# A change to a kernel

A Trainium2 kernel in raw Bass. Each change is traced through the code before it is run; then its result is given, and at the end why.

## The inputs

From the reference program:

~~~python
D_MODEL = 1024
BATCH = 1
SEQ = 512
DEPTH = 2
CHUNK = 64
Q_BLOCK = 128
HEAD_DIM = 64
N_HEADS_DIFF = 4
DIFF_V_DIM = 2 * HEAD_DIM
N_HEADS_SB = 8
N_HEADS_FOX = 8
W_DIFF = N_HEADS_DIFF * DIFF_V_DIM
W_SB = N_HEADS_SB * HEAD_DIM
W_FOX = N_HEADS_FOX * HEAD_DIM
D_MIX = W_DIFF + W_SB + W_FOX
ROT_DIM = HEAD_DIM // 4
ROPE_THETA = 500000.0
NORM_EPS = 1e-6
IN_SPLITS = [W_DIFF, W_DIFF, W_DIFF, W_DIFF,
             W_SB, W_SB, W_SB, W_SB,
             W_FOX, W_FOX, W_FOX, W_FOX,
             N_HEADS_FOX]
D_IN = sum(IN_SPLITS)
GRID_W = 64
CTX_LEN = 256
N_MIXERS = 4
EPS = 1e-6
NEG_INF = -1e30
F32 = jnp.float32
HY_ORDER = 2
HY_SHORT = 3
HY_EMB = 33
HY_FFN = 64
HY_FAST_DECAY = 0.3
HY_SLOW_DECAY = 1.5
HY_TARGET = 1e-2
HY_SHIFT = 0.05
SW_HQ = 16
SW_HKV = 4
SW_REP = SW_HQ // SW_HKV
SW_HD = 64
SW_WINDOW = 128
SW_BLOCK = SW_WINDOW
ROPE_BASE = 10000.0
GD_H = 8
GD_DK = 128
GD_DV = 128
GD_QK = GD_H * GD_DK
GD_V = GD_H * GD_DV
GD_CONV = 3
GD_CHUNK = 64
def setup_inputs(seed=0):
    out = dict(first_inputs(seed))
    for name, value in second_inputs(seed + 1).items():
        if name != "x":
            out[name + "_2"] = value
    return out
def setup_inputs(seed=0):
    import zlib
    import numpy as np
    out = dict(_drawn_inputs(seed))
    spreads = {}
    factors = {'diff_subln': 3.566,
     'ctx_2': 4.753,
     'ada_b_2': 3.944,
     'norm1_w_2': 8.0,
     'norm2_w_2': 39.707,
     'final_norm_w_2': 8.675,
     'hy_b_in_2': 7.938,
     'hy_short_b_2': 7.566,
     'hy_ffn_b1_2': 5.915,
     'hy_ffn_b2_2': 4.331,
     'hy_sin_freq_2': 8.0,
     'hy_b_out_2': 64.0,
     'sw_sink_2': 8.0}
    for name, (base, spread) in spreads.items():
        noise = np.random.default_rng([zlib.crc32(name.encode()), seed]).standard_normal(out[name].shape)
        drawn = base * np.exp(spread * noise) if base else spread * noise
        out[name] = jnp.asarray(drawn.astype(out[name].dtype))
    for name, factor in factors.items():
        out[name] = (out[name] * factor).astype(out[name].dtype)
    return out
~~~

## The kernel

This version passes the check below. Parts that the changes do not touch are left out, as marked.

~~~python
from contextlib import ExitStack
import math
import numpy as np
import concourse.bass as bass
from concourse import mybir
F32 = mybir.dt.float32
BF16 = mybir.dt.bfloat16
ALU = mybir.AluOpType
ACT = mybir.ActivationFunctionType
AX_X = mybir.AxisListType.X
P = 128
D = 1024
KD = D // P
T = 512
TC = 256
DEPTH = 2
# ... lines 17 to 23 left out
WSLOTS = 6
XSLOTS = 9
WCH = 2048
# ... lines 27 to 29 left out
    at = 0
# ... lines 31 to 34 left out
N_LV = _cols(LAYER_COLS, [("g_pre", KD), ("g_post", KD), ("subln", 1), ("lam_vec", 4), ("f_bias", 1),
                          ("lam_init", 1), ("one_minus", 1), ("ada_b", 48)])
N_GV = _cols(GLOBAL_COLS, [("c", 2 * KD), ("pick", 2), ("norm1", 2 * KD), ("norm2", 2 * KD), ("final", KD),
# ... lines 38 to 40 left out
def shape_constants():
# ... lines 42 to 49 left out
    rc, rs = np.ones((64, T), np.float32), np.zeros((64, T), np.float32)
# ... lines 51 to 68 left out
    for n, L in (("l", T), ("c", TC)):
        half = L // 2
        even, odd, t, s = 2 * np.arange(half), 2 * np.arange(half) + 1, np.arange(half), np.arange(half + 1)
        turn = lambda f, x: 2 * np.pi * ((x[:, None] * f[None, :]) % (4 * L)) / (4 * L)
# ... lines 73 to 80 left out
        tt = np.linspace(0.0, 1.0, L, dtype=np.float32)[:, None]
# ... lines 82 to 94 left out
    def __init__(self, at=0):
        self.at = at
# ... lines 97 to 100 left out
class Sems(dict):
# ... lines 102 to 105 left out
    def __getitem__(self, name):
        turn = self.sets[self.phase % 2]
        return turn[name] if name in turn else super().__getitem__(name)
class Engine:
# ... lines 110 to 112 left out
        self.last = None
        sems.phase = 0
    def mark(self, sem=None):
        sem = sem or f"{self.name}_step"
        self.counts[sem] = self.counts.get(sem, 0) + 1
        self.last = (self.sems[sem], self.counts[sem])
        return self.sems[sem]
def end_phase(A):
    if A.last:
        A.e.wait_ge(*A.last)
    if A.sems.phase:
        A.e.wait_ge(A.sems["cleared"], A.sems.phase)
    A.e.sem_inc(A.sems["arrived"], 1)
    A.sems.phase += 1
    A.e.wait_ge(A.sems["arrived"], 3 * A.sems.phase)
    A.counts = {}
    A.last = None
# ... lines 130 to 145 left out
def build(nc, a, out):
    with ExitStack() as ctx:
        S = Sems()
        S["arrived"] = ctx.enter_context(nc.semaphore("arrived"))
        S["cleared"] = ctx.enter_context(nc.semaphore("cleared"))
        for i in range(WSLOTS + XSLOTS):
            S[f"w_in{i}"] = ctx.enter_context(nc.semaphore(f"w_in{i}"))
        S["w_used"] = ctx.enter_context(nc.semaphore("w_used"))
        S["ff_in"] = ctx.enter_context(nc.semaphore("ff_in"))
        S["stored"] = ctx.enter_context(nc.semaphore("stored"))
        for turn, sems in zip("ab", S.sets):
# ... lines 157 to 161 left out
        XT_, CT_, HT_, W_ = total.take(KD * T), total.take(KD * TC), total.take(KD * (T + TC)), total.take(WSLOTS * WCH)
        ID_, ON_, GV_, LV_, LS_, MOD_ = (total.take(P), total.take(P), total.take(N_GV), total.take(N_LV),
                                         total.take(DEPTH * N_LV), total.take(2 * 96))
        MISC_ = total.take(96)
# ... lines 166 to 170 left out
        ps = ctx.enter_context(nc.psum_tensor("ps", [P, 8, 512], F32))
        def v(at, *dims, p=P, p0=0):
            n = int(np.prod(dims))
            x = M[p0:p0 + p, at:at + n]
            if len(dims) == 2:
                x = x.rearrange("p (a b) -> p a b", b=dims[1])
            if len(dims) == 3:
                x = x.rearrange("p (a b c) -> p a b c", b=dims[1], c=dims[2])
            return x
        XT, CT, HT = v(XT_, KD, T), v(CT_, KD, TC), v(HT_, KD, T + TC)
# ... lines 181 to 186 left out
        Wc = [v(W_ + i * WCH, KD, 512) if i % 2 == 0 else None for i in range(WSLOTS)]
        Wr = [v(W_ + i * WCH, 4, 1024) if i % 2 == 0 else None for i in range(WSLOTS)]
        IDENT, ONES = v(ID_, P), v(ON_, P)
        MISC = v(MISC_, 96)
# ... lines 191 to 194 left out
        def gv(name, i=0, n=1, p=P):
            at = GV_ + GLOBAL_COLS[name][0] + i
            return M[0:p, at:at + n]
# ... lines 198 to 200 left out
        def mod(layer, which, k, side):
            at = MOD_ + layer * 96 + (which * KD + k) * 2 + side
            return M[:, at:at + 1]
# ... lines 204 to 206 left out
        mm = nc.tensor.matmul
        tr = nc.tensor.transpose
        act = nc.scalar.activation
        tt, ts, stt = nc.vector.tensor_tensor, nc.vector.tensor_scalar, nc.vector.scalar_tensor_tensor
        class Stream:
            def __init__(self, e):
                self.e, self.n = e, 0
            def load(self, src):
                s = PLACE[self.n]
                if FREED[self.n]:
                    self.e.wait_ge(S["w_used"], FREED[self.n])
                if OPENED[self.n]:
                    self.e.wait_ge(S["arrived"], 3 * OPENED[self.n])
                self.e.dma_start(v(SLOT_AT[s], WCH), src).then_inc(S[f"w_in{s}"], 16)
                self.n += 1
            def get_half(self, extra=0):
                n = self.n + extra
                self.e.wait_ge(S[f"w_in{PLACE[n]}"], LANDED[n])
                return PLACE[n]
# ... lines 226 to 228 left out
                return s
            def next(self, halves=2):
                self.n += halves
            def done(self, pe, halves=2):
                self.e.wait_ge(*pe.last)
                self.e.sem_inc(S["w_used"], halves)
# ... lines 235 to 242 stand in the diff
        FIRST_OPEN = PHASES_TO_SWA - 4
        PLACE = [n % WSLOTS for n in range(BEFORE_FIRST)]
        PLACE += [FIRST_RING[m % len(FIRST_RING)] for m in range(12 * N_EXP)]
        BEFORE_LAST = len(PLACE) + 6 + 4
        PLACE += [FIRST_RING[m % WSLOTS] for m in range(6 + 4)]
        LAST_RING = [FIRST_RING[(10 + i) % WSLOTS] for i in range(WSLOTS)] + list(range(WSLOTS, WSLOTS + XSLOTS))
        PLACE += [LAST_RING[m % len(LAST_RING)] for m in range(12 * N_EXP)]
        OPENED = [None] * len(PLACE)
        for s_ in range(WSLOTS, WSLOTS + XSLOTS):
            for begin, phase_ in ((BEFORE_FIRST, FIRST_OPEN), (BEFORE_LAST, SLOT_OPEN[s_])):
                here = [n for n in range(begin, begin + 12 * N_EXP) if PLACE[n] == s_]
                if here:
                    OPENED[here[0]] = phase_
        LANDED, FREED, seen = [], [], {}
        for n, s_ in enumerate(PLACE):
# ... lines 258 to 261 left out
        def act_setup(A):
# ... lines 263 to 265 left out
            for dst, src in loads:
                e.dma_start(dst, src).then_inc(S["const_in"], 16)
            e.wait_ge(S["const_in"], 16 * len(loads))
            e.wait_ge(S["a_ready"], 1)
            act(SC[:, :, 0:2], gv("c", 0, 16).rearrange("p (k s) -> p k s", s=2), ACT.Silu).then_inc(A.mark(), 1)
# ... lines 271 to 295 left out
        def pe_sums(bank, x, start, stop, at=0):
# ... lines 297 to 302 left out
        def pe_spread(A, rs, n, banks, at=0):
# ... lines 304 to 308 left out
        def spread(banks, at=0):
# ... lines 310 to 312 left out
        def pe_norm(A, sq, rs, n, bank, turn, banks=None):
# ... lines 314 to 348 left out
        SMALL = MISC[:, 32:96]
# ... lines 350 to 537 left out
        def pe_attn(A):
            for s in range(len(UN) + LAG):
# ... lines 540 to 555 left out
                if s >= LAG:
                    u = s - LAG
                    kind, pair, i = UN[u]
                    done = u - 1 if kind == 0 else u
# ... lines 560 to 562 left out
                    lo = 512 - (i + 1) * P if kind == 1 else 0
                    for c in range(1 if kind == 0 else 2):
                        bank = 4 + (u % 2 if kind == 0 else c)
# ... lines 566 to 617 left out
        def dve_attn(A):
# ... lines 619 to 622 left out
                    nc.vector.tensor_copy(QT[:, pair, :], ps[:, 6 + hh % 2, :]).then_inc(A.mark("o_out"), 1)
# ... lines 624 to 629 left out
            for s in range(len(UN) + LAG + 1):
# ... lines 631 to 638 left out
                if 1 <= s <= len(UN):
# ... lines 640 to 643 left out
                    sums = SMALL[:, 32 + 2 * (u % 4):34 + 2 * (u % 4)]
# ... lines 645 to 654 left out
                    else:
                        p0, p1 = pset[:, 0, 0:kw], pset[:, 1, 0:kw]
# ... lines 657 to 771 left out
        def act_mod_norm(A, n, sq, rs, layer, which, turn, bank=7):
            L, X, H = side(n)
# ... lines 774 to 777 left out
        def dve_mod_norm(A, n, sq, rs, layer, which, norm, turn, banks):
            L, X, H = side(n)
# ... lines 780 to 782 left out
            stt(g, sc, 1.0, gv(norm, layer * KD, KD), ALU.add, ALU.mult).then_inc(A.mark(), 1)
            dve_invert(A, rs, turn)
            A.e.wait_ge(S["spread"], turn)
# ... lines 786 to 790 left out
        U3_, FWD_, INV_, ALT_ = ym.take(24 * 512), ym.take(4 * 2 * 256), ym.take(4 * 2 * 257), ym.take(257)
        KS_, HE_, H2_, HR_ = ym.take(4096), ym.take(4096), ym.take(513), ym.take(513)
        W3_, FB_ = ym.take(512), ym.take(512)
        assert ym.at <= AR_END, ym.at
        FB = v(FB_, 512, p=1)
        UNITS = [(0, 0), (1, 0), (0, 1), (1, 1)]
        HEP, HEM, HOM, HOP = 2, 3, 1, 0
        FILTER_OF = (HEP, HEM, HOM, HOP)
        DATA_OF = (0, 1, 1, 0)
        class Hy:
            def __init__(s, n):
                s.n = n
                s.L = L = (T, TC)[n]
                s.H = L // 2
# ... lines 805 to 811 stand in the diff
                s.HE = v(HE_, 4, s.ne * 512).rearrange("p a (t n) -> p a t n", n=512)
                s.H2, s.HR = v(H2_, L + 1), v(HR_, L + 1)
                other = (HT_, HT_ + 2048)[n]
                s.KS = [v(KS_, 4 * s.ne, 512), v(other, 4 * s.ne, 512)]
                s.Q_ = (HT_ + KD * T, HT_)[n]
                s.Q = v(s.Q_, 4, 512)
# ... lines 818 to 841 stand in the diff
            for m in range(4):
                A.e.wait_ge(S["filter_full"], done + m + 1)
                tt(y.HE[:, m, j, :], ps[:, bank + m, :], w[:, m, :], ALU.mult).then_inc(A.mark("filter_used"), 1)
            if j == 0:
                A.e.wait_ge(*A.last)
                tt(y.HE[0:1, 0, 0, :], y.HE[0:1, 0, 0, :], FB, ALU.add).then_inc(A.mark(biased), 1)
        def dve_filter_fold(A, y, j, half):
            ra, rb, rc, rd = (y.HE[:, m, j, :] for m in range(4))
            x0, x1 = y.Q[:, 0, :], y.Q[:, 1, :]
            A.e.wait_ge(*A.last)
            if half == 0:
                tt(x0, ra, rb, ALU.add).then_inc(A.mark(), 1)
                tt(x1, ra, rb, ALU.subtract).then_inc(A.mark(), 1)
                A.e.wait_ge(*A.last)
                tt(ra, rc, rd, ALU.add).then_inc(A.mark(), 1)
                tt(rb, rc, rd, ALU.subtract).then_inc(A.mark(), 1)
            else:
                tt(rc, x0, ra, ALU.add).then_inc(A.mark(), 1)
                tt(rd, x0, ra, ALU.subtract).then_inc(A.mark(), 1)
                A.e.wait_ge(*A.last)
                tt(ra, x1, rb, ALU.add).then_inc(A.mark(), 1)
                tt(rb, x1, rb, ALU.subtract).then_inc(A.mark("filter_folded"), 1)
        def act_hy_a(A, y):
            e = A.e
            L = y.L
            pairs = [(v(FWD_, 4 * y.ne * y.H), a[f"k_fwd_{y.tag}"]), (v(INV_, 4 * y.ne * (y.H + 1)), a[f"k_inv_{y.tag}"]),
                     (y.ALT, a[f"k_alt_{y.tag}"]),
                     (v(HR_, L, p=33), a[f"k_pos_{y.tag}"]), (v(FB_, 64, p=33), a["hy_ffn_w1_2"]),
                     (v(FB_ + 64, P, p=64), a["hy_ffn_w2_2"])]
            for dst, src in pairs:
                e.dma_start(dst, src).then_inc(S["const_in"], 16)
            act_mod_norm(A, y.n, v(KS_, KD, L), v(y.Q_, L), 0, 0, 1)
            for r in range(2):
                A.e.wait_ge(S["b_ready"], r + 1)
                act(v(H2_, L, p=(64, P)[r]), v(y.Q_, L, p=(64, P)[r]), ACT.Sin).then_inc(A.mark("c_ready"), 1)
            for j in range(24):
                A.e.wait_ge(S["psum_full"], j + 1)
                if j >= 2:
                    A.e.wait_ge(S["dve_out"], j - 1)
                if j == 0:
                    A.e.wait_ge(S["d_ready"], 1)
                act(y.UT[j % 2][:, 1:L + 1], ps[:, j % 4, 0:L], ACT.Identity, bias=gv("hy_b_in", j)).then_inc(A.mark("act_out"), 1)
# ... lines 884 to 890 stand in the diff
            pe_norm(A, v(KS_, KD, L), v(y.Q_, L), L, 7, 1, y.norm_banks)
            A.e.wait_ge(S["const_in"], 16 * 6)
            mm(ps[0:64, 6, 0:L], v(FB_, 64, p=33), v(HR_, L, p=33), start=True, stop=True).then_inc(A.mark("e_ready"), 1)
            _, _, H = side(y.n)
            for j in range(24):
                if j % 4 == 0:
                    s = st.get()
                if j >= 4:
                    A.e.wait_ge(S["act_out"], j - 3)
                for k in range(KD):
                    if j == 0:
                        A.e.wait_ge(S["h_ready"], k + 1)
                    m = mm(ps[:, j % 4, 0:L], Wc[s][:, k, (j % 4) * P:(j % 4 + 1) * P], H[:, k, :],
                           start=(k == 0), stop=(k == KD - 1))
                    if k == 0 and j % 4 == 0 and j:
                        m.then_inc(S["w_used"], 2)
                m.then_inc(A.mark("psum_full"), 1)
                if j == 1:
                    A.e.wait_ge(S["c_ready"], 1)
                    mm(ps[:, 5, 0:L], v(FB_ + 64, P, p=64), v(H2_, L, p=64), start=True, stop=True).then_inc(A.mark("e_ready"), 1)
                for t in range(y.ne):
                    if j == FILTER_AT[t]:
                        if t == 0:
                            A.e.wait_ge(S["const_in"], 16 * 9)
                            A.e.wait_ge(S["i_ready"], 1)
                        for m in range(4):
                            if t:
                                A.e.wait_ge(S["filter_used"], m + 1)
                            pe_filter(A, y, t, m, 4 + m)
                if j == 23:
                    st.done(A)
                elif j % 4 == 3:
                    st.next()
            end_phase(A)
        FILTER_AT = (17, 19)
        MAGIC = 1.5 * 2.0 ** 23
        PI2_HI = 6.28125
        PI2_LO = TWO_PI - PI2_HI
        PI_IN = 3.1415925
# ... lines 930 to 935 stand in the diff
                x, n = v(y.Q_, L, p=rows), v(y.Q_ + 512, L, p=rows)
                src = ps[0:rows, 6 - r, 0:L]
                ts(x, src, gv("ffn_b1" if r == 0 else "ffn_b2", p=rows), gv("freq", r, p=rows), ALU.add, ALU.mult).then_inc(A.mark(), 1)
                A.e.wait_ge(*A.last)
                ts(n, x, 1 / TWO_PI, MAGIC, ALU.mult, ALU.add).then_inc(A.mark(), 1)
                A.e.wait_ge(*A.last)
                ts(n, n, -MAGIC, None, ALU.add).then_inc(A.mark(), 1)
# ... lines 943 to 947 left out
                ts(x, x, PI_IN, -PI_IN, ALU.min, ALU.max).then_inc(A.mark("b_ready"), 1)
                A.e.wait_ge(S["c_ready"], r + 1)
# ... lines 950 to 953 left out
            for u in y.UT:
                nc.vector.memset(u[:, 0:1], 0.0).then_inc(A.mark(), 1)
                nc.vector.memset(u[:, L + 1:L + 2], 0.0).then_inc(A.mark("d_ready" if u is y.UT[1] else None), 1)
            for j in range(24):
                u, o = y.UT[j % 2], y.U3[:, j, :]
                A.e.wait_ge(S["act_out"], j + 1)
                ts(o, u[:, 1:L + 1], gv("hy_sw", 24 + j), gv("hy_sb", j), ALU.mult, ALU.add).then_inc(A.mark(), 1)
                A.e.wait_ge(*A.last)
                stt(o, u[:, 0:L], gv("hy_sw", j), o, ALU.mult, ALU.add).then_inc(A.mark(), 1)
# ... lines 963 to 970 left out
        LAST = len(UNITS) - 1
        def pe_hy_b(A, y, st):
            ne = y.ne
            def spectrum(n):
                A.e.wait_ge(S["filter_folded"], ne * n)
                A.e.sem_inc(S["w_used"], ne)
                st.n += ne
                if n:
                    A.e.wait_ge(S["turned_out"], 2 * ne * n)
                for i in range(4 * ne):
                    kind, g = i // ne, i % ne
                    if i >= 4:
                        A.e.wait_ge(S["act_out"], 4 * ne * n + i - 3)
                    for t in range(ne):
                        m = mm(ps[:, i % 4, :], y.FWD[:, kind, t, g * P:(g + 1) * P], y.HE[:, FILTER_OF[kind], t, :],
                               start=(t == 0), stop=(t == ne - 1))
                    m.then_inc(A.mark("psum_full"), 1)
            def filters(n):
                A.e.wait_ge(S["filter_in"], 48 * n)
                A.e.wait_ge(S["act_out"], 4 * ne * n)
                for j in range(ne):
                    for m in range(4):
                        if j:
                            A.e.wait_ge(S["filter_used"], 4 * (ne * (n - 1) + j - 1) + m + 1)
                        pe_filter(A, y, j, m, m)
            def turn(n):
                A.e.wait_ge(S["data_folded"], n + 1)
                if n < LAST:
                    A.e.wait_ge(S["filter_used"], 4 * ne * (n + 1))
                else:
                    A.e.wait_ge(S["act_out"], 4 * ne * (n + 1))
                for j in range(2 * ne):
                    for b in range(4):
                        m = tr(ps[:, j, b * P:(b + 1) * P], y.FOLD[:, j // ne, b, j % ne * P:(j % ne + 1) * P], IDENT)
                    m.then_inc(A.mark("turned"), 1)
            def data(n):
                c, o = UNITS[n]
                A.e.wait_ge(S["turned_out"], 2 * ne * (n + 1))
                if n:
                    A.e.wait_ge(S["o_out"], 4 * n)
                for i in range(2 * ne):
                    if i >= 2:
                        A.e.wait_ge(S["product_read"], 2 * ne * n + i - 1)
                    for part in range(2):
                        kind = 2 * part + i // ne
                        g = i % ne
                        for t in range(ne):
                            m = mm(ps[:, 4 + 2 * (i % 2) + part, :], y.FWD[:, kind, t, g * P:(g + 1) * P],
                                   y.natural(c)[:, DATA_OF[kind] * ne + t, :], start=(t == 0), stop=(t == ne - 1))
                    m.then_inc(A.mark("c_ready"), 1)
            def inverse(n):
                KS = y.KS[n % 2]
                for b in range(4):
                    bank = 4 + 2 * (b % 2)
                    cols = slice(b * P, (b + 1) * P)
                    sums = [ps[:, bank, 0:y.H + 1], ps[:, bank + 1, 0:y.H + 1]]
                    if b == 0:
                        A.e.wait_ge(S["product_read"], 2 * ne * (n + 1) - 1)
                    if b >= 2:
                        A.e.wait_ge(S["o_out"], 4 * n + b - 1)
                    for i in range(2 * ne):
                        if b == 0:
                            A.e.wait_ge(S["d_ready"], 2 * ne * n + i + 1)
                        kind, g = i // ne, i % ne
                        mm(sums[kind], KS[:, i, cols], y.INV[:, kind, g, :], start=(i == 0), stop=(i == 2 * ne - 1))
                        m = mm(sums[1 - kind], KS[:, 2 * ne + i, cols], y.INV[:, 2 + kind, g, :],
                               start=(i == 0), stop=(i == 2 * ne - 1))
                        if i == 0:
                            mm(sums[0], KS[0:1, 2 * ne, cols], y.ALT, start=False, stop=False)
                    m.then_inc(A.mark("o_full"), 1)
# ... lines 1041 to 1052 left out
        def act_hy_b(A, y):
            ne = y.ne
            load_filter_out(A.e, S["filter_in"], 1)
            for n in range(-1, LAST + 1):
                if n < LAST:
                    KS = y.KS[(n + 1) % 2]
                    if n >= 1:
                        A.e.wait_ge(S["o_full"], 4 * n)
                    for i in range(4 * ne):
                        A.e.wait_ge(S["psum_full"], 4 * ne * (n + 1) + i + 1)
                        act(KS[:, i, :], ps[:, i % 4, :], ACT.Copy,
                            scale=gv("dft_" + y.tag, 0 if i in (0, 2 * ne) else 1)).then_inc(A.mark("act_out"), 1)
# ... lines 1065 to 1080 left out
        def dve_hy_b(A, y):
            ne, L, H = y.ne, y.L, y.H
            def products(n):
                KS = y.KS[n % 2]
                q = [y.Q[:, i, :] for i in range(4)]
                A.e.wait_ge(S["act_out"], 4 * ne * (n + 1))
                for i in range(2 * ne):
                    A.e.wait_ge(S["c_ready"], 2 * ne * n + i + 1)
                    bank = 4 + 2 * (i % 2)
                    ur, ui = ps[:, bank, :], ps[:, bank + 1, :]
                    kr, ki = KS[:, i, :], KS[:, 2 * ne + i, :]
                    tt(q[0], ur, kr, ALU.mult).then_inc(A.mark(), 1)
                    tt(q[1], ui, ki, ALU.mult).then_inc(A.mark(), 1)
                    tt(q[2], ur, ki, ALU.mult).then_inc(A.mark(), 1)
                    tt(q[3], ui, kr, ALU.mult).then_inc(A.mark("product_read"), 1)
                    A.e.wait_ge(*A.last)
                    tt(kr, q[0], q[1], ALU.subtract).then_inc(A.mark(), 1)
                    if i == 0:
                        tt(ki, q[2], q[3], ALU.add).then_inc(A.mark(), 1)
                        A.e.wait_ge(*A.last)
                        nc.vector.tensor_copy(kr[0:1], q[0][0:1]).then_inc(A.mark(), 1)
                        ts(ki[0:1], q[1][0:1], -1.0, None, ALU.mult).then_inc(A.mark("d_ready"), 1)
                    else:
                        tt(ki, q[2], q[3], ALU.add).then_inc(A.mark("d_ready"), 1)
                    A.e.wait_ge(*A.last)
            def fold(n):
                c = UNITS[n][0]
                for b in range(4):
                    u = y.U3[:, 4 * c + b, :]
                    tt(y.FOLD[:, 0, b, :], u[:, 0:H], u[:, H:L][:, ::-1], ALU.add).then_inc(A.mark(), 1)
                    tt(y.FOLD[:, 1, b, :], u[:, 0:H], u[:, H:L][:, ::-1], ALU.subtract)\
                        .then_inc(A.mark("data_folded" if b == 3 else None), 1)
            def filters(n):
                A.e.wait_ge(S["psum_full"], 4 * ne * n)
                for j in range(ne):
                    dve_filter(A, y, n, j, 4 * (ne * (n - 1) + j), 0, "b_ready")
            def gate(n, b):
                c, o = UNITS[n]
                z = y.U3[:, 4 * c + b, :]
                pa, pb = ps[:, 4 + 2 * (b % 2), 0:H + 1], y.Q[:, 2 + b % 2, 0:H + 1]
                A.e.wait_ge(S["copied"], 4 * n + b + 1)
                tt(z[:, 0:H], pa[:, 1:H + 1], pb[:, 1:H + 1], ALU.add).then_inc(A.mark(), 1)
                tt(z[:, H:L][:, ::-1], pa[:, 0:H], pb[:, 0:H], ALU.subtract).then_inc(A.mark("o_out"), 1)
                A.e.wait_ge(*A.last)
                tt(z, z, y.U3[:, 8 * (o + 1) + 4 * c + b, :], ALU.mult).then_inc(A.mark(), 1)
            for n in range(-1, LAST + 1):
                if n >= 0:
                    products(n)
                if n < LAST:
                    fold(n + 1)
                if n + 2 <= LAST:
                    filters(n + 2)
                if n < 0:
                    A.e.wait_ge(S["turned"], 2 * ne)
                for b in range(4):
                    if n >= 0:
                        gate(n, b)
                    if n + 2 <= LAST and b < 2 * ne:
# ... lines 1139 to 1144 stand in the diff
                    s = st.get()
                for k in range(KD):
                    m = mm(ps[:, b, 0:L], Wc[s][:, k, (b % 4) * P:(b % 4 + 1) * P], src[:, k, :],
                           start=(k == 0), stop=(k == KD - 1))
                    if k == 0 and b == 4:
                        m.then_inc(S["w_used"], 2)
                m.then_inc(A.mark("psum_full"), 1)
                if b == 3:
                    st.next()
            st.done(A)
            end_phase(A)
        def dve_proj_out(A, n, tmp, layer, bias):
            L, X, _ = side(n)
            for b in range(KD):
                A.e.wait_ge(S["psum_full"], b + 1)
                g = mod(layer, 2, b, n)
                if bias:
                    ts(tmp, ps[:, b, 0:L], gv(bias, b), g, ALU.add, ALU.mult).then_inc(A.mark(), 1)
                    A.e.wait_ge(*A.last)
                    tt(X[:, b, :], X[:, b, :], tmp, ALU.add).then_inc(A.mark(), 1)
                    A.e.wait_ge(*A.last)
                else:
                    stt(X[:, b, :], ps[:, b, 0:L], g, X[:, b, :], ALU.mult, ALU.add).then_inc(A.mark(), 1)
            end_phase(A)
# ... lines 1169 to 1181 left out
        GROUP = 4
# ... lines 1183 to 1251 left out
        def act_load_gate(A, m_):
            e = A.e
            e.dma_start(m_.RTR, a["router"][m_.layer].rearrange("p (k n) -> p k n", n=32)).then_inc(S["const_in"], 16)
            e.dma_start(m_.IO, a["k_iota"]).then_inc(S["const_in"], 16)
            e.wait_ge(S["const_in"], 32)
        def act_moe_a(A, m_):
# ... lines 1258 to 1266 left out
            for z, n in enumerate(m_.sides):
                L, _, t0 = m_.side(n)[0:3]
                A.e.wait_ge(S["maxima"], z + 1)
                for t in range(L // P):
                    act(m_.AFF[:, t0 + t, :], m_.AFF[:, t0 + t, :], ACT.Exp,
                               bias=MISC[:, 48 + t0 + t:49 + t0 + t], accum_out=MISC[:, 56 + t0 + t:57 + t0 + t]).then_inc(A.mark(), 1)
# ... lines 1273 to 1275 left out
        def pe_moe_a(A, m_):
            for z, n in enumerate(m_.sides):
                L, _, H = side(n)
                pe_norm(A, m_.SQ(L), m_.RS(L), L, 7, z + 1, GATE_BANKS[z])
            for z, n in enumerate(m_.sides):
                L, _, H = side(n)
# ... lines 1282 to 1287 left out
            for z, n in enumerate(m_.sides):
                L, _, _ = side(n)
# ... lines 1290 to 1318 left out
        def pe_moe_b(A, m_):
# ... lines 1320 to 1325 left out
            for z, n in enumerate(m_.sides):
                H = side(n)[2]
# ... lines 1328 to 1404 left out
        def pe_aux(A, m_, spot):
            for n in m_.spots.get(spot, ()):
                kind, i, j = m_.jobs[n]
                bank = m_.banks[n]
                _, _, _, HN, SEL = m_.side(0)
                _, _, _, HNC, SELC = m_.side(1)
# ... lines 1411 to 1782 left out
        def pe_sw_a(A, st):
            pe_norm(A, SQW(T), v(RT2_, T), T, 7, 1, SW_BANKS[0])
            for j, (w, n, t) in enumerate(SWT):
                L, _, H = side(n)
# ... lines 1787 to 1885 left out
        def pe_sw_c(A):
            for s in range(len(SU) + SLAG):
                u = s - SLAG
                if s < len(SU):
# ... lines 1890 to 1894 left out
                    lo = TC + window(i)[0] * P
# ... lines 1896 to 1942 left out
        def act_sw_c(A):
            for s in range(len(SU) + SLAG):
# ... lines 1945 to 1957 left out
                if s < len(SU):
# ... lines 1959 to 1966 left out
                    for c in range(2):
                        act(PW[s % 4][:, c, 0:wd], score_cols(s, c, 0, wd), ACT.Exp,
                            bias=MISC[:, 32 + at + c:33 + at + c], accum_out=MISC[:, 40 + at + c:41 + at + c]).then_inc(A.mark(), 1)
# ... lines 1970 to 2024 left out
        MOES = [Moe(0), Moe(1)]
        @block.sync
        def _(sp):
# ... lines 2028 to 2032 left out
            for l in range(DEPTH):
                wi, wo, wa = (a[n][bass.ds(l, 1)] for n in ("w_in", "w_out", "ada_w_2"))
                for c in range(12):
                    for w in (wi, wa):
                        for half in range(2):
                            st.load(w[:, 2 * c + half].rearrange("o p n -> (o p) n"))
                for c in range(6):
                    st.load(wo[:, c].rearrange("o p n -> (o p) n"))
            for y in HYENAS:
                for c in range(12):
                    st.load(a["hy_w_in_2"][c])
# ... lines 2044 to 2050 stand in the diff
                st.load(a["sw_w_in_2"][c])
            for c in range(4):
                st.load(a["sw_w_out_2"][c])
            experts(1)
        @block.tensor
        def _(e):
            A = Engine(e, "pe", S)
            st = Stream(e)
            def moe(m_):
                pe_moe_a(A, m_)
                pe_moe_b(A, m_)
                (pe_moe_both if m_.ctx else pe_moe_d)(A, m_, st)
            A.e.wait_ge(S["a_ready"], 2)
            pe_next_stat(A, 0)
            end_phase(A)
            for l in range(DEPTH):
# ... lines 2067 to 2076 stand in the diff
            pe_proj_out(A, st, OS, T)
            moe(MOES[1])
            pe_norm(A, v(AR_, KD, T), v(AR_ + 4096, T), T, 7, 1, (0, 1, 2, 3))
        @block.scalar
        def _(e):
            A = Engine(e, "act", S)
            def moe(m_):
                act_moe_a(A, m_)
                act_moe_b(A, m_)
                act_moe_d(A, m_)
            act_setup(A)
            for l in range(DEPTH):
# ... lines 2089 to 2100 stand in the diff
            act_load_gate(A, MOES[1])
            end_phase(A)
            moe(MOES[1])
            act_final(A)
        @block.vector
        def _(e):
            A = Engine(e, "dve", S)
            def moe(m_):
                dve_moe_a(A, m_)
                dve_moe_b(A, m_)
                dve_moe_d(A, m_)
            dve_setup(A)
            for l in range(DEPTH):
# ... lines 2114 to 2123 stand in the diff
            dve_proj_out(A, 0, None, 1, None)
            moe(MOES[1])
            dve_final(A)
# ... lines 2127 to 2133 stand in the diff
    col = lambda x: f(x).reshape(-1, P).T
    def short(x):
        x = f(x)
        o = np.zeros((P, x.shape[-1]), np.float32)
        o[:x.shape[0]] = x
        return o
    lvs = []
    for l in range(DEPTH):
        li = 0.8 - 0.6 * math.exp(-0.3 * l)
        parts = {
            "g_pre": col(inp["pre_norm"][l]), "g_post": col(inp["post_norm"][l]), "subln": col(inp["diff_subln"][l]),
            "lam_vec": short(f(inp["diff_lambda"][l]).T), "f_bias": short(f(inp["forget_bias"][l])[:, None]),
# ... lines 2146 to 2181 left out
    for at, (x, y, cx, cy) in enumerate(((g, u, 0, 0), (g, u, 1, 1), (d, d, 0, 1))):
        for half in range(2):
# ... lines 2184 to 2188 left out
def prepare(inputs):
# ... lines 2190 to 2192 left out
    w_in = f("w_in")
# ... lines 2194 to 2222 left out
~~~

## The check

Each version is built for the chip and then run in the instruction-level simulator with its race detector on. The run must end, and the outputs must be finite and agree with the reference within bounds. A version can fail by a data race, a semaphore race, a deadlock, NaN or inf, wrong values, a read of memory that it has not written, or a refusal by the build. The simulator fills memory that was never written with NaN and refuses most reads of bytes that still belong to an earlier tile.

## Change 1, to the kernel above

~~~diff
--- before.py
+++ after.py
@@ -235,8 +235,8 @@
                 self.n += halves
         N_HYB = 2 * (12 + 12 + 3)
         H_PHASES = 3
-        HY_SLOTS = [12 + 4 * (L // P // 2) + 4 for L in (T, TC)]
-        PHASES_TO_SWA = 1 + DEPTH * H_PHASES + 2 * 3 + 3
+        HY_SLOTS = [12 + 4 * (T // P // 2), 12 + 4 * (TC // P // 2) + 2 * 4]
+        PHASES_TO_SWA = 1 + DEPTH * H_PHASES + 5 + 3
         SLOT_OPEN = {s: PHASES_TO_SWA + (1 if s == WSLOTS else 2 if s < WSLOTS + 7 else 5) for s in range(WSLOTS, WSLOTS + XSLOTS)}
         BEFORE_FIRST = DEPTH * N_HYB + sum(HY_SLOTS)
         FIRST_RING = [(BEFORE_FIRST + i) % WSLOTS for i in range(WSLOTS)] + [WSLOTS + 5, WSLOTS + 6]
@@ -805,7 +805,8 @@
                 s.tag = "lc"[n]
                 s.norm_banks = ((2, 3, 4, 5), (2, 3))[n]
                 s.ne = L // P // 2
-                s.U3 = v(U3_, 24, L)
+                s.U3_ = U3_ + 4096 * n
+                s.U3 = v(s.U3_, 24, L)
                 s.FWD = v(FWD_, 4, s.ne * s.H).rearrange("p a (t f) -> p a t f", f=s.H)
                 s.INV = v(INV_, 4, s.ne * (s.H + 1)).rearrange("p a (f t) -> p a f t", t=s.H + 1)
                 s.ALT = v(ALT_, s.H + 1, p=1)
@@ -818,24 +819,29 @@
                 s.FOLD = v(s.Q_, 8, s.H).rearrange("p (a b) t -> p a b t", a=2)
                 s.UT = [v(KS_ + i * 516, L + 2) for i in range(2)]
             def natural(s, c):
-                return v(U3_ + 4 * c * s.L, 2 * s.ne, 512)
+                return v(s.U3_ + 4 * c * s.L, 2 * s.ne, 512)
         HYENAS = [Hy(0), Hy(1)]
+        CX_HE = [v(at, 4, 512) for at in (HE_, HE_ + 2048)]
+        CX_FOLD = v(INV_ + 516, 8, TC // 2).rearrange("p (a b) t -> p a b t", a=2)
+        OUT_TMP = [v(U3_ + 10240 + 512 * i, 512) for i in range(4)]
+        W3_AT, FB_AT = (W3_, FWD_ + 512), (FB_, FWD_ + 1024)
+        OUT_BIAS = MISC[:, 48:56]
         def window_slot(e, y, n, j):
             at = DEPTH * N_HYB + sum(HY_SLOTS[:y.n]) + 12 + n * y.ne + j
             e.wait_ge(S[f"w_in{PLACE[at]}"], LANDED[at])
             return v(SLOT_AT[PLACE[at]], 4, 512)
-        def load_filter_out(e, sem, n):
+        def load_filter_out(e, sem, n, at=0):
             c, o = UNITS[n]
             for d in range(2):
                 lo = o * 2048 + d * 1024 + c * 512
-                e.dma_start(v(W3_, 512, p=64, p0=64 * d), a["hy_ffn_w3_2"][:, lo:lo + 512]).then_inc(sem, 16)
-            e.dma_start(FB, a["hy_filter_bias_2"][o:o + 1, c * 512:(c + 1) * 512]).then_inc(sem, 16)
-        def pe_filter(A, y, j, m, bank):
+                e.dma_start(v(W3_AT[at], 512, p=64, p0=64 * d), a["hy_ffn_w3_2"][:, lo:lo + 512]).then_inc(sem, 16)
+            e.dma_start(v(FB_AT[at], 512, p=1), a["hy_filter_bias_2"][o:o + 1, c * 512:(c + 1) * 512]).then_inc(sem, 16)
+        def pe_filter(A, y, j, m, bank, at=0):
             r = 64 * (m % 2)
             lo = j * P
             h = (y.H2, y.H2, y.HR, y.HR)[m]
             lo += (0, 1, 1, 0)[m]
-            mm(ps[:, bank, :], h[r:r + 64, lo:lo + P], v(W3_, 512, p=64, p0=r), start=True, stop=True)\
+            mm(ps[:, bank, :], h[r:r + 64, lo:lo + P], v(W3_AT[at], 512, p=64, p0=r), start=True, stop=True)\
                 .then_inc(A.mark("filter_full"), 1)
         def dve_filter(A, y, n, j, done, bank, biased=None):
             w = window_slot(A.e, y, n, j)
@@ -884,7 +890,10 @@
                 if j == 3:
                     A.e.wait_ge(S["e_ready"], 2)
                     load_filter_out(e, S["const_in"], 0)
-            A.e.wait_ge(S["const_in"], 16 * 9)
+                    if y.n:
+                        e.wait_ge(S["const_in"], 16 * 9)
+                        load_filter_out(e, S["const_in"], 1, 1)
+            A.e.wait_ge(S["const_in"], 16 * (12 if y.n else 9))
             end_phase(A)
         def pe_hy_a(A, y, st):
             L = y.L
@@ -930,6 +939,8 @@
         def dve_hy_a(A, y):
             L = y.L
             dve_mod_norm(A, y.n, v(KS_, KD, L), v(y.Q_, L), 0, 0, "norm1", 1, y.norm_banks)
+            if y.n:
+                tt(OUT_BIAS, gv("hy_b_out", 0, KD), v(MOD_, 48, 2)[:, 2 * KD:3 * KD, 0], ALU.mult).then_inc(A.mark(), 1)
             for r in range(2):
                 A.e.wait_ge(S["e_ready"], r + 1)
                 rows = (64, P)[r]
@@ -1139,6 +1150,229 @@
                         dve_filter_fold(A, y, b // 2, b % 2)
                 A.e.wait_ge(*A.last)
             end_phase(A)
+        CX = HYENAS[1]
+        CX_BANKS = (2, 3, 0, 1)
+        CX_AT = DEPTH * N_HYB + HY_SLOTS[0] + 12
+        def pe_ctx_b(A, st):
+            H = CX.H
+            def filters(n, bank):
+                if n >= 2:
+                    A.e.wait_ge(S["filter_in"], 48 * (n - 1))
+                    A.e.wait_ge(S["act_out"], 4 * n)
+                for m in range(4):
+                    pe_filter(A, CX, 0, m, bank + m, n % 2)
+            def turn(n):
+                A.e.wait_ge(S["data_folded"], n + 1)
+                if n:
+                    A.e.wait_ge(S["filter_used"], 4 * n)
+                for j in range(2):
+                    for b in range(4):
+                        m = tr(ps[:, j, b * P:(b + 1) * P], CX_FOLD[:, j, b, :], IDENT)
+                    m.then_inc(A.mark("turned"), 1)
+            def spectrum(n):
+                if n:
+                    A.e.wait_ge(S["filter_folded"], n)
+                A.e.sem_inc(S["w_used"], 1)
+                for i in range(4):
+                    if i == 2:
+                        A.e.wait_ge(S["turned_out"], 2 * (n + 1))
+                    mm(ps[:, CX_BANKS[i], :], CX.FWD[:, i, 0, :], CX_HE[n % 2][:, FILTER_OF[i], :], start=True, stop=True)\
+                        .then_inc(A.mark("psum_full"), 1)
+            def data(n):
+                c, o = UNITS[n]
+                A.e.wait_ge(S["turned_out"], 2 * (n + 1))
+                for i in range(2):
+                    if n:
+                        A.e.wait_ge(S["o_out"], 4 * n - 1 + i)
+                    for part in range(2):
+                        kind = 2 * part + i
+                        if part and i + n:
+                            A.e.wait_ge(S["j_ready"], 2 * n + i)
+                        m = mm(ps[:, 4 + 2 * i + part, :], CX.FWD[:, kind, 0, :], CX.natural(c)[:, DATA_OF[kind], :], start=True, stop=True)
+                    m.then_inc(A.mark("c_ready"), 1)
+            def inverse(n):
+                KS = CX.KS[n % 2]
+                for b in range(4):
+                    cols = slice(b * P, (b + 1) * P)
+                    bank = 4 + 2 * (b % 2)
+                    sums = [ps[:, bank, 0:H + 1], ps[:, bank, 256:256 + H + 1]]
+                    if b >= 2:
+                        A.e.wait_ge(S["o_out"], 4 * n + b - 1)
+                    for i in range(2):
+                        if b == 0:
+                            A.e.wait_ge(S["d_ready"], 2 * n + i + 1)
+                        mm(sums[i], KS[:, i, cols], CX.INV[:, i, 0, :], start=(i == 0), stop=(i == 1))
+                        m = mm(sums[1 - i], KS[:, 2 + i, cols], CX.INV[:, 2 + i, 0, :], start=(i == 0), stop=(i == 1))
+                        if i == 0:
+                            mm(sums[0], KS[0:1, 2, cols], CX.ALT, start=False, stop=False)
+                    m.then_inc(A.mark("o_full"), 1)
+            def out_chunk(b, bank):
+                at = CX_AT + 4 + b // 4 * 2
+                for half in range(2):
+                    A.e.wait_ge(S[f"w_in{PLACE[at + half]}"], LANDED[at + half])
+                for k in range(KD):
+                    m = mm(ps[:, bank, :], Wc[PLACE[at]][:, k, (b % 4) * P:(b % 4 + 1) * P], HYENAS[0].U3[:, k, :],
+                           start=(k == 0), stop=(k == KD - 1))
+                    if k == 0 and b == 5:
+                        m.then_inc(S["w_used"], 2)
+                m.then_inc(A.mark("k_ready"), 1)
+            filters(1, 4)
+            turn(0)
+            spectrum(0)
+            A.e.wait_ge(S["filter_used"], 4)
+            out_chunk(0, 7)
+            for n in range(4):
+                data(n)
+                if n < LAST:
+                    turn(n + 1)
+                    spectrum(n + 1)
+                if n + 2 <= LAST:
+                    filters(n + 2, 0)
+                A.e.wait_ge(S["product_read"], 2 * n + 1)
+                out_chunk(2 * n + 1, 5)
+                inverse(n)
+                if n < LAST:
+                    out_chunk(2 * n + 2, 7)
+            st.n += 4 + 2
+            st.done(A)
+            end_phase(A)
+        def act_ctx_b(A):
+            H = CX.H
+            def turned(n):
+                c = UNITS[n][0]
+                for j in range(2):
+                    A.e.wait_ge(S["turned"], 2 * n + j + 1)
+                    act(CX.natural(c)[:, j, :], ps[:, j, :], ACT.Copy).then_inc(A.mark("turned_out"), 1)
+            def spectrum(n):
+                KS = CX.KS[n % 2]
+                if n >= 2:
+                    A.e.wait_ge(S["o_full"], 4 * (n - 1))
+                for i in range(4):
+                    A.e.wait_ge(S["psum_full"], 4 * n + i + 1)
+                    act(KS[:, i, :], ps[:, CX_BANKS[i], :], ACT.Copy, scale=gv("dft_c", 0 if i in (0, 2) else 1))\
+                        .then_inc(A.mark("act_out"), 1)
+            def out_chunk(b, bank):
+                A.e.wait_ge(S["k_ready"], b + 1)
+                if b >= 4:
+                    A.e.wait_ge(S["n_ready"], b - 3)
+                act(OUT_TMP[b % 4], ps[:, bank, :], ACT.Identity, bias=OUT_BIAS[:, b:b + 1], scale=mod(0, 2, b, 0))\
+                    .then_inc(A.mark("j_ready"), 1)
+            load_filter_out(A.e, S["filter_in"], 2, 0)
+            turned(0)
+            spectrum(0)
+            A.e.wait_ge(S["filter_full"], 4)
+            A.e.wait_ge(S["b_ready"], 1)
+            load_filter_out(A.e, S["filter_in"], 3, 1)
+            out_chunk(0, 7)
+            for n in range(4):
+                if n < LAST:
+                    turned(n + 1)
+                    spectrum(n + 1)
+                out_chunk(2 * n + 1, 5)
+                for b in range(4):
+                    A.e.wait_ge(S["o_full"], 4 * n + b + 1)
+                    if b >= 2:
+                        A.e.wait_ge(S["o_out"], 4 * n + b - 1)
+                    act(CX.Q[:, 2 + b % 2, 0:H + 1], ps[:, 4 + 2 * (b % 2), 256:256 + H + 1], ACT.Copy).then_inc(A.mark("copied"), 1)
+                if n < LAST:
+                    out_chunk(2 * n + 2, 7)
+            end_phase(A)
+        def dve_ctx_b(A):
+            L, H = CX.L, CX.H
+            q = [CX.Q[:, i, :] for i in range(4)]
+            def fold(n):
+                c = UNITS[n][0]
+                if n:
+                    A.e.wait_ge(S["turned"], 2 * n)
+                for b in range(4):
+                    u = CX.U3[:, 4 * c + b, :]
+                    tt(CX_FOLD[:, 0, b, :], u[:, 0:H], u[:, H:L][:, ::-1], ALU.add).then_inc(A.mark(), 1)
+                    tt(CX_FOLD[:, 1, b, :], u[:, 0:H], u[:, H:L][:, ::-1], ALU.subtract)\
+                        .then_inc(A.mark("data_folded" if b == 3 else None), 1)
+            def filters(n, bank):
+                w = window_slot(A.e, CX, n, 0)
+                HE = CX_HE[n % 2]
+                if n >= 2:
+                    A.e.wait_ge(S["psum_full"], 4 * (n - 1))
+                for m in range(4):
+                    A.e.wait_ge(S["filter_full"], 4 * (n - 1) + m + 1)
+                    tt(HE[:, m, :], ps[:, bank + m, :], w[:, m, :], ALU.mult).then_inc(A.mark("filter_used"), 1)
+                A.e.wait_ge(*A.last)
+                tt(HE[0:1, 0, :], HE[0:1, 0, :], v(FB_AT[n % 2], 512, p=1), ALU.add).then_inc(A.mark("b_ready"), 1)
+            def filter_fold(n, half):
+                ra, rb, rc, rd = (CX_HE[n % 2][:, m, :] for m in range(4))
+                x0, x1 = q[0], q[1]
+                A.e.wait_ge(*A.last)
+                if half == 0:
+                    tt(x0, ra, rb, ALU.add).then_inc(A.mark(), 1)
+                    tt(x1, ra, rb, ALU.subtract).then_inc(A.mark(), 1)
+                    A.e.wait_ge(*A.last)
+                    tt(ra, rc, rd, ALU.add).then_inc(A.mark(), 1)
+                    tt(rb, rc, rd, ALU.subtract).then_inc(A.mark(), 1)
+                else:
+                    tt(rc, x0, ra, ALU.add).then_inc(A.mark(), 1)
+                    tt(rd, x0, ra, ALU.subtract).then_inc(A.mark(), 1)
+                    A.e.wait_ge(*A.last)
+                    tt(ra, x1, rb, ALU.add).then_inc(A.mark(), 1)
+                    tt(rb, x1, rb, ALU.subtract).then_inc(A.mark("filter_folded"), 1)
+            def products(n):
+                KS = CX.KS[n % 2]
+                A.e.wait_ge(S["act_out"], 4 * (n + 1))
+                for i in range(2):
+                    A.e.wait_ge(S["c_ready"], 2 * n + i + 1)
+                    ur, ui = ps[:, 4 + 2 * i, :], ps[:, 5 + 2 * i, :]
+                    kr, ki = KS[:, i, :], KS[:, 2 + i, :]
+                    A.e.wait_ge(*A.last)
+                    tt(q[0], ur, kr, ALU.mult).then_inc(A.mark(), 1)
+                    tt(q[1], ui, ki, ALU.mult).then_inc(A.mark(), 1)
+                    tt(q[2], ur, ki, ALU.mult).then_inc(A.mark(), 1)
+                    tt(q[3], ui, kr, ALU.mult).then_inc(A.mark("product_read"), 1)
+                    A.e.wait_ge(*A.last)
+                    tt(kr, q[0], q[1], ALU.subtract).then_inc(A.mark(), 1)
+                    if i == 0:
+                        tt(ki, q[2], q[3], ALU.add).then_inc(A.mark(), 1)
+                        A.e.wait_ge(*A.last)
+                        nc.vector.tensor_copy(kr[0:1], q[0][0:1]).then_inc(A.mark(), 1)
+                        ts(ki[0:1], q[1][0:1], -1.0, None, ALU.mult).then_inc(A.mark("d_ready"), 1)
+                    else:
+                        tt(ki, q[2], q[3], ALU.add).then_inc(A.mark("d_ready"), 1)
+            def gate(n, b):
+                c, o = UNITS[n]
+                z = CX.U3[:, 4 * c + b, :]
+                pa, pb = ps[:, 4 + 2 * (b % 2), 0:H + 1], CX.Q[:, 2 + b % 2, 0:H + 1]
+                A.e.wait_ge(S["copied"], 4 * n + b + 1)
+                tt(z[:, 0:H], pa[:, 1:H + 1], pb[:, 1:H + 1], ALU.add).then_inc(A.mark(), 1)
+                tt(z[:, H:L][:, ::-1], pa[:, 0:H], pb[:, 0:H], ALU.subtract).then_inc(A.mark("o_out"), 1)
+                A.e.wait_ge(*A.last)
+                tt(z, z, CX.U3[:, 8 * (o + 1) + 4 * c + b, :], ALU.mult).then_inc(A.mark(), 1)
+            fold(0)
+            filters(1, 4)
+            fold(1)
+            filter_fold(1, 0)
+            filter_fold(1, 1)
+            for n in range(4):
+                products(n)
+                if n + 2 <= LAST:
+                    filters(n + 2, 0)
+                    filter_fold(n + 2, 0)
+                gate(n, 0)
+                gate(n, 1)
+                if n + 2 <= LAST:
+                    filter_fold(n + 2, 1)
+                gate(n, 2)
+                gate(n, 3)
+                if n + 2 <= LAST:
+                    A.e.wait_ge(*A.last)
+                    fold(n + 2)
+            A.e.wait_ge(S["n_ready"], KD)
+            end_phase(A)
+        def pool_ctx_b(A):
+            gp = nc.gpsimd.tensor_tensor
+            def out_chunk(b):
+                A.e.wait_ge(S["j_ready"], b + 1)
+                gp(XT[:, b, :], XT[:, b, :], OUT_TMP[b % 4], ALU.add).then_inc(A.mark("n_ready"), 1)
+            for b in range(KD):
+                out_chunk(b)
         def pe_proj_out(A, st, src, L):
             for b in range(KD):
                 if b % 4 == 0:
@@ -2044,7 +2278,7 @@
                 for c, _o in UNITS:
                     for j in range(y.ne):
                         st.load(a[f"k_win_{y.tag}"][c * y.ne + j])
-                for c in range(4):
+                for c in list(range(4)) * (2 * y.n):
                     st.load(a["hy_w_out_2"][c])
             experts(0)
             for c in range(6):
@@ -2067,10 +2301,11 @@
                 pe_hyb_proj(A, st)
                 pe_attn(A)
                 pe_hyb_out(A, st)
-            for y in HYENAS:
-                pe_hy_a(A, y, st)
-                pe_hy_b(A, y, st)
-                pe_proj_out(A, st, y.U3, y.L)
+            pe_hy_a(A, HYENAS[0], st)
+            pe_hy_b(A, HYENAS[0], st)
+            pe_hy_a(A, HYENAS[1], st)
+            pe_ctx_b(A, st)
+            pe_proj_out(A, st, HYENAS[1].U3, TC)
             moe(MOES[0])
             pe_sw_a(A, st)
             pe_sw_c(A)
@@ -2089,12 +2324,12 @@
                 act_hyb_proj(A, l)
                 act_attn(A)
                 act_hyb_out(A, l)
-            for y in HYENAS:
-                act_hy_a(A, y)
-                act_hy_b(A, y)
-                if y.n == 1:
-                    act_load_gate(A, MOES[0])
-                end_phase(A)
+            act_hy_a(A, HYENAS[0])
+            act_hy_b(A, HYENAS[0])
+            act_hy_a(A, HYENAS[1])
+            act_ctx_b(A)
+            act_load_gate(A, MOES[0])
+            end_phase(A)
             moe(MOES[0])
             act_sw_a(A)
             act_sw_c(A)
@@ -2114,10 +2349,11 @@
                 dve_hyb_proj(A, l)
                 dve_attn(A)
                 dve_hyb_out(A)
-            for y in HYENAS:
-                dve_hy_a(A, y)
-                dve_hy_b(A, y)
-                dve_proj_out(A, y.n, v(y.Q_, y.L), 0, "hy_b_out")
+            dve_hy_a(A, HYENAS[0])
+            dve_hy_b(A, HYENAS[0])
+            dve_hy_a(A, HYENAS[1])
+            dve_ctx_b(A)
+            dve_proj_out(A, 1, v(HYENAS[1].Q_, TC), 0, "hy_b_out")
             moe(MOES[0])
             dve_sw_a(A)
             dve_sw_c(A)
@@ -2127,7 +2363,9 @@
         @block.gpsimd
         def _(e):
             A = Engine(e, "pool", S)
-            for _p in range(PHASES_TO_SWA + 3 + 3):
+            for p in range(PHASES_TO_SWA + 3 + 3):
+                if p == PHASES_TO_SWA - 5:
+                    pool_ctx_b(A)
                 clear_last_phase(A)
 def pack_vectors(inp):
     f = lambda x: np.asarray(x, np.float32)
~~~

### Trace

1. The hunks, in order.
 - Stream constants: `HY_SLOTS` becomes 20 and 24, and `PHASES_TO_SWA` becomes 15.
 - `Hy`: the context `U3` moves to `U3_ + 4096`.
 - New aliases: `CX_HE`, `CX_FOLD`, `OUT_TMP`, `W3_AT`, `FB_AT`, `OUT_BIAS`. `load_filter_out` and `pe_filter` gain `at`.
 - `act_hy_a`: a second filter load for the context, on `const_in`.
 - `dve_hy_a`: writes `OUT_BIAS`.
 - New `pe_ctx_b`, `act_ctx_b`, `dve_ctx_b`, `pool_ctx_b`: banks 0-7 and `filter_in`, `k_ready`, `j_ready`, `n_ready` among others.
 - Sync loads of `hy_w_out_2`, twice for the context and none for the latent side.
 - The four engine programs, and the gpsimd phase loop.

2. Do the stream numbers agree? Latent entries start at 108: 12 inputs, 8 windows, no output weights. Context starts at 128: inputs 128-139, windows 140-143, outputs 144-151. The sum is 152, as before (24 + 20 then, 20 + 24 now). `CX_AT` = 108 + 20 + 12 = 140. Chunks 0-3 use 144 (slot 0), chunks 4-7 use 146 (slot 2), both even, so `Wc` exists. `w_used` rises once per `spectrum`, by 2 at b = 5 (after spectrum(3)), and by 2 in `done`: 140 + 4 + 2 + 2 = 148. `st.n += 4 + 2` and `done` also give 148. Entry 146 needs 140 freed and 147 needs 141 freed, both before chunk 4. This closes.

3. Does the pool step fall in the right phase? Phase 0 is setup, 1-6 the hybrid layers, 7-8 the latent Hyena, 9 the context a part, 10 `ctx_b`, 11 the projection, 12-14 the experts. `PHASES_TO_SWA - 5` is 10. DVE waits `n_ready` 8 before arriving, so the pool adds end inside the phase. The body of `clear_last_phase` and the list of semaphore names are left out.

4. Do the aliases overlap? Context `U3` is words 4096-10239 of U3, `OUT_TMP` 10240-12287, and the latent result 0-4095. `CX_FOLD` is INV words 516-1539 of 2056; the context INV uses 516. `W3_AT[1]` and `FB_AT[1]` take FWD words 512-1535; the context FWD uses 512. `CX_HE` fills the 4096 words of HE. No overlap. In the projection phase, `SLOT_AT` for the slots opened there is left out, so their distance from the moved U3 cannot be checked. GpSimd reads only SBUF here (`XT`, `OUT_TMP`), so its operands are legal.

5. `OUT_BIAS`: indices 16-23 of `v(MOD_, 48, 2)` at side 0 are exactly `mod(0, 2, k, 0)`. `ps*g + b*g` equals the old `(ps + b)*g`. It is written in phase 9 and read in phase 10.

6. Filter load in `act_hy_a`: `load_filter_out(e, S["const_in"], 0)` takes `const_in` from 96 to 144. The new `e.wait_ge(S["const_in"], 16 * 9)` stands before the second load, so PE's wait for 144 can only be met by the first nine DMAs. Final value is 192. This closes.

7. Is the same care taken with `filter_in`? ACT issues `load_filter_out(A.e, S["filter_in"], 2, 0)`: three DMAs, 48 counts. It then runs `turned(0)` and `spectrum(0)`, waits `filter_full` 4 and `b_ready` 1, and issues `load_filter_out(A.e, S["filter_in"], 3, 1)`: 48 more. The `filter_full` wait comes from `filters(1, 4)` and the `b_ready` wait from the DVE window multiply; both use the set loaded in phase 9. Neither follows load 2. No instruction waits on `filter_in` before load 3 is issued.

8. The consumer is PE `filters(2, 0)`: `A.e.wait_ge(S["filter_in"], 48 * (n - 1))`, that is 48. Before it, `data(0)` at i = 1, part = 1 waits `j_ready` 1, which comes from `out_chunk(0, 7)` on ACT, after load 3 was issued. So six DMAs may be in flight on one semaphore when PE waits for 48. The Trainium skill's DMA page says completion is not FIFO per issuing engine, and that two DMAs in flight sharing one semaphore let a wait pass before the first has landed. For example, 40 counts of load 2 and 8 of load 3 meet the wait with `W3_AT[0]` partly stale. For n = 3 the wait is 96, the full sum, which is sound. The wait for 48 is a semaphore race on every schedule.

9. PSUM banks 0-3. `turn(1)` writes banks 0 and 1 after `spectrum(0)` used them. ACT's reads precede its `out_chunk(0)`, whose `j_ready` 1 PE has waited for. `filters(2, 0)` waits `act_out` 8, covering both spectra, and `turn(2)` waits `filter_used` 8. These close.

10. PSUM banks 4-7. `data(1)` waits `o_out` 3 for bank 4, `j_ready` 2 for bank 5, `o_out` 4 for bank 6 and `j_ready` 3 for bank 7. Chunk 1 into bank 5 waits `product_read` 1. The inverse's b = 2 waits `o_out` 4n + 1. These close.

11. The inverse itself: `sums = [ps[:, bank, 0:H + 1], ps[:, bank, 256:256 + H + 1]]` puts both sums in one bank (columns 0-128 and 256-384), where the old code used two banks. For i = 0 the issue order is `sums[0]` with `start=True`, `sums[1]` with `start=True`, then `mm(sums[0], KS[0:1, 2, cols], CX.ALT, start=False, stop=False)`. The skill's PSUM page says a first matmul clears the written bits of the whole 2 KiB bank on its quadrants. The second start clears the first sum's bits, so the ALT matmul overwrites `sums[0]` and the i = 0 product is lost. At i = 1, `sums[1 - i]` and `sums[i]` accumulate onto set bits, but the lost term does not return. On a chip that gives finite wrong values for every unit.

12. DVE and Pool order: `fold(1)` waits `turned` 2 before reusing `CX_FOLD`, and `fold(2)` waits `turned` 4 and its own last gate. `OUT_TMP[b % 4]` is reused at b = 4 after `n_ready` 1. `filters(2)` overwrites `CX_HE[0]` after `psum_full` 4. No cycle appears: load 3 needs `filters(1)` and its window, both ahead of PE's first dependence on ACT's chunk 0.

13. Two faults stand. The shared bank in `inverse` spoils values. The `filter_in` wait for 48 with 96 counts possible comes earlier, at `filters(2)` in the first unit, before `inverse(0)`, and is the kind the race detector looks for. The forecast is a semaphore race, with the shared bank behind it if the detector treats those DMAs as ordered.

Verdict before the run: it fails with a semaphore race (chance of passing: 4 in 100).

### Result

The version failed with a semaphore race.

~~~text
SemaphoreRace: PE (I-5330) waits for semaphore $162 filter_in_a >= 48, which can be met by Activation (I-12810) (incremented it to 16), Activation (I-12811) (incremented it to 32), Activation (I-12812) (incremented it to 48) and also by Activation (I-12827) (incremented it to 64), Activation (I-12828) (incremented it to 80), Activation (I-12829) (incremented it to 96): on hardware the wait may pass after either.
~~~

## Trying a fix

Steps 7 and 8 found it: I-12810 to I-12812 are load 2, I-12827 to I-12829 load 3, I-5330 the wait in `filters(2, 0)`. Load 3 must follow load 2's 48, so ACT waits there. Step 11's shared bank needs one sum finished before the other starts.

~~~diff
--- before.py
+++ after.py
@@ -1199,11 +1199,11 @@
                     if b >= 2:
                         A.e.wait_ge(S["o_out"], 4 * n + b - 1)
+                    if b == 0:
+                        A.e.wait_ge(S["d_ready"], 2 * n + 2)
                     for i in range(2):
-                        if b == 0:
-                            A.e.wait_ge(S["d_ready"], 2 * n + i + 1)
-                        mm(sums[i], KS[:, i, cols], CX.INV[:, i, 0, :], start=(i == 0), stop=(i == 1))
-                        m = mm(sums[1 - i], KS[:, 2 + i, cols], CX.INV[:, 2 + i, 0, :], start=(i == 0), stop=(i == 1))
+                        mm(sums[i], KS[:, i, cols], CX.INV[:, i, 0, :], start=True, stop=False)
                         if i == 0:
                             mm(sums[0], KS[0:1, 2, cols], CX.ALT, start=False, stop=False)
+                        m = mm(sums[i], KS[:, 3 - i, cols], CX.INV[:, 3 - i, 0, :], start=False, stop=True)
                     m.then_inc(A.mark("o_full"), 1)
             def out_chunk(b, bank):
@@ -1263,4 +1263,5 @@
             A.e.wait_ge(S["filter_full"], 4)
             A.e.wait_ge(S["b_ready"], 1)
+            A.e.wait_ge(S["filter_in"], 48)
             load_filter_out(A.e, S["filter_in"], 3, 1)
             out_chunk(0, 7)
~~~

ACT's wait orders load 3 after all three increments that PE counts, and load 2 needs nothing from ACT afterwards, so no cycle arises. In `inverse` each sum closes before the next start clears the bits, and the data of the first stay. The wait for `d_ready` 2n + 2 needs no output of `inverse`. The left-out `SLOT_AT` against the moved `U3`, and other users of `MISC`, remain a risk. Chance of passing: 80 in 100.

The patched version passed the check.

The pass confirms that load 3 now comes after load 2's full count; the patched version was not run on a chip. The `filter_in` wait cures the race. The `inverse` hunk was not tested alone, and its `d_ready` 2n + 2 wait gives up starting the i = 0 matmuls after the first product. The forecast's "needs no output of `inverse`" holds only for the same n: `data(n)` waits `o_out` of earlier gates.

## Why change 1 failed

For a wait for at least a count, an uncounted increment is safe when it is ordered after the wait or after the increments that the wait counted; load 3 was ordered after neither. The Trainium skill's DMA page gives the hardware side: two DMAs in flight on one semaphore can pass a wait early. On a chip, PE could then read `W3_AT[0]` partly stale; not run. In the earlier kernel the printed lines show one load on `filter_in`, before the loop of `act_hy_b`.

The trace in hindsight. Steps 7 and 8 decided it. One detail of step 7 is false: in `dve_ctx_b` the window multiply marks `filter_used`, and `b_ready` is marked by the bias add after it, which reads `FB_AT[1]`; that set was also loaded in phase 9, so the step's conclusion stands. Step 8's sample of 40 plus 8 is possible arithmetic, not a measured case. Step 11's second fault, two starts in one bank, is not shown by a run: the first run stopped at the race, and the patched version finishes `sums[0]` before it starts `sums[1]`. Steps 3 and 4 left `clear_last_phase` and `SLOT_AT` open; the pass of the patched version, which leaves those lines alone, settles them for the simulator only.

To carry over. When a change lets a second batch of DMAs start on a semaphore that a reader tests at an intermediate count, check that the second batch is ordered after the increments that the reader counts, or after the reader's wait. A wait on the first batch's full count before the second batch is issued gives the first of these; either is enough.
